# A change to a kernel

A Trainium2 kernel in raw Bass. Each change is traced through the code before it is run; then its result is given, and at the end why.

## The inputs

From the reference program:

~~~python
D_MODEL = 1024
BATCH = 1
SEQ = 1024
DEPTH = 2
ML_HEADS = 4
ML_DK = 64
ML_DV = 128
ML_CHUNK = 64
CONV_K = 4
GLA_HEADS = 4
GLA_DK = 64
GLA_DV = 128
GLA_CHUNK = 64
GLA_LOWRANK = 16
GLA_TAU = 16.0
ML_QK_W = ML_HEADS * ML_DK
ML_V_W = ML_HEADS * ML_DV
GLA_QK_W = GLA_HEADS * GLA_DK
GLA_V_W = GLA_HEADS * GLA_DV
AB_SPLITS = (2 * ML_QK_W, ML_V_W, ML_V_W, ML_HEADS, ML_HEADS, GLA_QK_W, GLA_QK_W, GLA_V_W, GLA_V_W, GLA_LOWRANK)
AB_IN = sum(AB_SPLITS)
AB_OUT = ML_V_W + GLA_V_W
SWA_Q_HEADS = 16
SWA_KV_HEADS = 2
SWA_HEAD_DIM = 64
SWA_GROUP = SWA_Q_HEADS // SWA_KV_HEADS
WINDOW = 128
ROT_DIM = SWA_HEAD_DIM // 4
ROPE_THETA = 500000.0
QKV_W = (SWA_Q_HEADS + 2 * SWA_KV_HEADS) * SWA_HEAD_DIM
N_GROUPS = 4
EXPERTS_PER_GROUP = 8
N_EXPERTS = N_GROUPS * EXPERTS_PER_GROUP
TOP_K = 2
D_FF_EXPERT = 512
MOE_BLOCK = 128
EPS = 1e-6
kernel_name = "hybrid_mlstm_gla_swa_hmoe"
F32 = jnp.float32
~~~

The reference program's inputs, by name, type and shape:

~~~text
x: float32 [1, 1024, 1024]
positions: int32 [1, 1024]
mix_norm: float32 [2, 1024]
ffn_norm: float32 [2, 1024]
final_norm: float32 [1024]
ab_w_in: float32 [1, 1024, 3096]
ab_conv_w: float32 [1, 4, 512]
ab_conv_b: float32 [1, 512]
ml_igate_b: float32 [1, 4]
ml_fgate_b: float32 [1, 4]
ml_head_norm: float32 [1, 512]
gla_w_lr_up: float32 [1, 16, 256]
gla_gate_b: float32 [1, 256]
gla_head_norm: float32 [1, 512]
ab_w_out: float32 [1, 1024, 1024]
swa_w_qkv: float32 [1, 1024, 1280]
swa_b_qkv: float32 [1, 1280]
swa_sinks: float32 [1, 16]
swa_w_o: float32 [1, 1024, 1024]
swa_b_o: float32 [1, 1024]
router_group_w: float32 [2, 1024, 4]
router_group_b: float32 [2, 4]
router_expert_w: float32 [2, 1024, 32]
router_expert_b: float32 [2, 32]
expert_w_gate: float32 [2, 32, 1024, 512]
expert_w_up: float32 [2, 32, 1024, 512]
expert_w_down: float32 [2, 32, 512, 1024]
~~~

## The kernel

This version passes the check below. Parts that the changes do not touch are left out, as marked.

~~~python
from contextlib import ExitStack
import concourse.bass as bass
from concourse import mybir
F32 = mybir.dt.float32
F32R = mybir.dt.float32r
I32 = mybir.dt.int32
U32 = mybir.dt.uint32
ALU = mybir.AluOpType
ACT = mybir.ActivationFunctionType
AX = mybir.AxisListType
ds = bass.ds
P = 128
BANK = 512
# ... lines 14 to 20 left out
Q_HEADS, KV_HEADS, HEAD_DIM, WINDOW = 16, 2, 64, 128
# ... lines 22 to 67 left out
        self.both, self.before = (exact[:, at:at + 128].rearrange("p (t e) -> p t e", t=4) for at in (768, 896))
# ... lines 69 to 91 left out
        last = v.tensor_scalar(R.before[:, 0], R.hot[:, 0, 0], 0.0, None, ALU.mult)
    else:
        last = v.tensor_tensor(R.before[:, t % 4], R.before[:, (t - 1) % 4].bitcast(F32), R.both[:, (t - 1) % 4].bitcast(F32), ALU.add)
# ... lines 95 to 111 left out
        last = v.scalar_tensor_tensor(R.block_hot[:, k], bc(c["iota"][:, 0:LEVELS], 2, N_EXPERTS), R.level[:, k:k + 1], bc(R.valued[:, k], 1, LEVELS), ALU.is_equal, ALU.mult)
# ... lines 113 to 120 left out
        last = mm(entered, R.slot_hot[:, k], R.block_hot[:, k].rearrange("p l n -> p (l n)"), start=(k == 0), stop=(k == 1))
# ... lines 122 to 153 left out
def experts(nc, keeper, c, A, layer, R, logits, weight, u_rows, y_rows, raw, raw_ready, over, after, ahead):
# ... lines 155 to 159 left out
    with ExitStack() as ctx:
# ... lines 161 to 171 left out
        (last_hi, last_lo), hot = split_tensor(mem, "last", [P, 1024]), mem.sb("hot", [P, 8, P], F32R)
# ... lines 173 to 254 left out
        def tensor(pe):
            pe.sem_inc(unit_done, SPLIT)
            pe.sem_inc(hid_turned_s, 1)
            def turn_x(e, j, pair):
                pe.wait_ge(gathered[j], 16 * pair + 16)
                for k in range(8):
                    last = nc.tensor.transpose(x_turned[:, k], x_rows[j][:, k * P:(k + 1) * P], c["ident"][:])
# ... lines 262 to 287 left out
            def turn_hid(e):
                pe.wait_ge(hid_ready, e + 2)
                for k in range(4):
                    last = nc.tensor.transpose(hid_turned[:, k], hid[:, k * P:(k + 1) * P], c["ident"][:])
# ... lines 292 to 300 left out
            for k in range(24):
                nc.tensor.transpose(x_turned[:, k % 4], c["ident"][:], c["ident"][:])
            pe.wait_ge(gathered[0], 16)
            for half in range(2):
                for k in range(4 * half, 4 * half + 4):
                    last = nc.tensor.transpose(x_turned[:, k], x_rows[0][:, k * P:(k + 1) * P], c["ident"][:])
# ... lines 307 to 328 left out
            for k in range(14):
                nc.tensor.transpose(x_turned[:, k % 4], c["ident"][:], c["ident"][:])
            down_of(E - 1, (last_pair, 6))
        def scalar(act):
            def make_hi(unit):
                act.wait_ge(raw_ready[raw_slot(unit)], loaded_count(unit))
                act.wait_ge(unit_done, number(unit) + 1)
                nc.scalar.activation(split[split_slot(unit)][0][:], raw[raw_slot(unit)][:], ACT.Copy).then_inc(hi_ready, 1)
            def x_high(e):
                act.wait_ge(x_turned_s, e + 1)
                nc.scalar.activation(x_hi[:], x_turned[:], ACT.Copy).then_inc(x_hi_s, 1)
# ... lines 340 to 343 left out
            def hid_high(e):
                act.wait_ge(hid_turned_s, e + 2)
                nc.scalar.activation(hid_hi[:], hid_turned[:], ACT.Copy).then_inc(hid_hi_s, 1)
            def copy_y(e, j, down_unit):
                act.wait_ge(unit_done, done_count(down_unit))
                act.wait_ge(y_free, e + 1)
                nc.scalar.activation(y[j][:], y_out[:], ACT.Copy).then_inc(y_copied, 1)
# ... lines 351 to 354 left out
            for half, (turned, done) in enumerate(((first_turned, first_hi), (x_turned_s, x_hi_s))):
                act.wait_ge(turned, 1)
                nc.scalar.activation(x_hi[:, 4 * half:4 * half + 4], x_turned[:, 4 * half:4 * half + 4], ACT.Copy).then_inc(done, 1)
# ... lines 358 to 387 left out
            for cols in row_halves:
                nc.scalar.activation(last_hi[:, cols], y_out[:, cols], ACT.Copy, scale=w_slot[:] if weighted else 1.0).then_inc(last_hi_made, 1)
# ... lines 390 to 392 left out
        def vector(dve):
# ... lines 394 to 441 left out
            if weighted:
                dve.drain()
                v.tensor_tensor(last_parts[:].rearrange("p (t n) -> p t n", t=8), bc(c["ident"][:], 1, 8), bc(w_last[:], 2, P), ALU.mult)\
# ... lines 445 to 486 left out
        def until_last_rows(engine, halves=2):
# ... lines 488 to 509 left out
def experts_over(nc, keeper, c, A, layer, R, u_rows, y_rows):
# ... lines 511 to 514 left out
    with ExitStack() as ctx:
# ... lines 516 to 527 left out
        def each_block(engine, body, first=None, last=None):
# ... lines 529 to 565 left out
        def tensor(pe):
            pe.sem_inc(s["y_made"], 1)
            def body(b, e):
                pe.wait_ge(s["gathered"], 16 * b + 16)
                for k in range(8):
                    last = nc.tensor.transpose(x_turned[:, k], x_rows[:, k * P:(k + 1) * P], c["ident"][:])
# ... lines 572 to 579 left out
                for k in range(4):
                    last = nc.tensor.transpose(hid_turned[:, k], hid[:, k * P:(k + 1) * P], c["ident"][:])
# ... lines 582 to 589 left out
        def scalar(act):
            def body(b, e):
# ... lines 592 to 595 left out
                nc.scalar.activation(y[:], y_out[:], ACT.Copy).then_inc(s["y_copied"], 1)
# ... lines 597 to 646 left out
def make_constants(nc, mem, A):
    c = {}
    for name, shape, dt in (
        ("ident", [P, P], F32), ("tri", [P, P], F32), ("tri_strict", [P, P], F32R), ("ones_exact", [P, P], F32R),
# ... lines 651 to 682 left out
def fill_patterns(nc, c, pool, router):
    for name, value in (("ident", 0.0), ("eps", EPS), ("ones_exact", 1.0), ("tri", 1.0), ("tri_gla", 1.0 / GLA_TAU),
# ... lines 685 to 691 left out
    for name, (pattern, step), op, fill in (
        ("ident", down, ALU.not_equal, 1.0), ("tri", up, ALU.is_ge, 0.0),
# ... lines 694 to 704 left out
    nc.gpsimd.tensor_tensor(c["tri_strict"][:], c["tri"][:], c["ident"][:], ALU.subtract)
# ... lines 706 to 712 left out
def layer0(nc, c, A, h, row_loads, const_loads, logits, router, gate_rows, u_rows, R, raw_ring, ring_ready, ahead):
    T, SLOTS, RAW, UNITS = 8, 3, 3, 9
    with ExitStack() as ctx:
# ... lines 716 to 772 left out
        bank = lambda n: pairs[n // 2][:, (n % 2) * BANK:(n % 2 + 1) * BANK]
# ... lines 774 to 791 left out
        names = ("rows_ready", "consts_ready", "filled", "by_channel_turned", "by_channel_made", "small_ready", "small_split", "rooted", "rows_made", "turned_u",
# ... lines 793 to 796 left out
                 "scored", "prob_made", "prob_turned", "prob_copied", "att_masked", "k_end_made", "k_turned", "k_rows_made", "k_end_copied",
                 "states_made", "s_odd_made", "s_even_made", "ml_made", "comb_made", "state_made", "gla_made", "gla_copied",
                 "ml_scaled", "shifts_made", "spread_done", "rstd_made", "rows_scaled", "rows_gated", "w_hi_made", "w_lo_made", "gain_ready", "router_ready",
                 "o_turned", "o_hi_made", "o_lo_made", "o_made", "h_made", "h_rooted", "r_rows_made", "r_turned", "r_cols_made", "r_done",
# ... lines 801 to 809 left out
        GATES, VALUES, N, GROUPS = 16, 32, 48, 24
# ... lines 811 to 814 left out
        with nc.Block() as block:
            @block.sync
            def _(sp):
# ... lines 818 to 867 left out
                for t in range(T):
# ... lines 869 to 877 left out
                    if t + 3 == T:
                        sp.wait_ge(s["gla_made"], T)
                        sp.wait_ge(s["prob_made"], T)
# ... lines 881 to 939 left out
            def _(pe):
                mm = nc.tensor.matmul
                pe.wait_ge(s["filled"], 1)
                def early_turns(n):
                    for k in range(n):
                        nc.tensor.transpose(bank(3)[:, (k % 4) * P:(k % 4 + 1) * P], c["ident"][:], c["ident"][:])
                def turn_x(t):
# ... lines 947 to 950 left out
                    for k in range(8):
                        last = nc.tensor.transpose(x_turned[t % 2][:, k], rows[t % 2][:, k * P:(k + 1) * P], c["ident"][:])
# ... lines 953 to 994 left out
                def turn_if():
                    pe.wait_ge(s["small_copied"], 4)
                    rows_ = slice(IF_HIGH, IF_LOW + 8)
                    for t in range(T):
                        last = nc.tensor.transpose(if_turned[:, t], small_cols[rows_, span(t)], c["ident"][rows_, rows_])
# ... lines 1000 to 1011 left out
                def spread_r(t):
# ... lines 1013 to 1015 left out
                    for head in range(4):
                        last = nc.tensor.transpose(bank(6 + t % 2)[:, span(head)], bc(r[:, t, head], 1, P), c["ident"][:])
# ... lines 1018 to 1034 left out
                def scores(t):
# ... lines 1036 to 1049 left out
                    last.then_inc(s["scored"], 1)
                def turn_keys(t):
# ... lines 1052 to 1056 left out
                    for a in range(2):
                        nc.tensor.transpose(C_[:, a * P:(a + 1) * P], qk[:, 2 + a, span(t)], c["ident"][:])
                    for a in range(2):
                        last = nc.tensor.transpose(C_[:, 256 + a * P:256 + (a + 1) * P], k_end[t % 2][:, a], c["ident"][:])
                    last.then_inc(s["k_turned"], 1)
                def turn_prob(t):
                    pe.wait_ge(s["prob_made"], t + 1)
                    pe.wait_ge(s["k_end_copied"], t + 1)
                    for j in range(4):
                        last = nc.tensor.transpose(C_[:, j * P:(j + 1) * P], prob[:, j * P:(j + 1) * P], c["ident"][:])
                    last.then_inc(s["prob_turned"], 1)
# ... lines 1068 to 1121 left out
                def turn_out(u, half):
# ... lines 1123 to 1138 left out
                    for k in range(4 * half, 4 * half + 4):
                        last = nc.tensor.transpose(out_bank(u, half)[:, (k % 4) * P:(k % 4 + 1) * P], h[:, u, k * P:(k + 1) * P], c["ident"][:])
# ... lines 1141 to 1161 left out
                def turn_rows(u, half):
# ... lines 1163 to 1172 left out
                    for k in range(4 * half, 4 * half + 4):
                        last = nc.tensor.transpose(row_bank(u, half)[:, (k % 4) * P:(k % 4 + 1) * P], h[:, u, k * P:(k + 1) * P], c["ident"][:])
# ... lines 1175 to 1249 left out
                def idle_turns(n):
                    for k in range(n):
                        nc.tensor.transpose(ODD[:, (k % 4) * P:(k % 4 + 1) * P], c["ident"][:], c["ident"][:])
# ... lines 1253 to 1291 left out
                nc.tensor.transpose(bank(0)[:, 0:60], channel_rows, c["ident"][0:60, 0:60]).then_inc(s["by_channel_turned"], 1)
# ... lines 1293 to 1332 left out
            def _(act):
# ... lines 1334 to 1342 left out
                def u_high(t):
                    act.wait_ge(s["turned_u"], t + 1)
                    a.activation(u_hi[:, t], x_turned[t % 2], ACT.Copy).then_inc(s["u_hi_made"], 1)
                def unit_high(i):
# ... lines 1347 to 1354 left out
                    a.activation(unit_hi[:, place(i)], raw[i % RAW][:], ACT.Copy, scale=c["mix_gain0"][:, i % 8:i % 8 + 1]).then_inc(s["unit_hi_made"], 1)
                def copy_small(half):
# ... lines 1357 to 1360 left out
                    for rows_ in (slice(0, LR_LOW + LOWRANK), slice(IF_HIGH, IF_LOW + 8)):
                        a.activation(small_cols[rows_, half * BANK:(half + 1) * BANK], x[rows_], ACT.Copy).then_inc(s["small_copied"], 1)
# ... lines 1363 to 1450 left out
                def copy_k_end(t):
# ... lines 1452 to 1454 left out
                    a.activation(k_end_rows[:], C_[:, 256:512], ACT.Copy).then_inc(s["k_end_copied"], 1)
                def copy_prob(t):
                    act.wait_ge(s["prob_turned"], t + 1)
                    if t >= 1:
                        act.wait_ge(s["ml_made"], t)
                    a.activation(prob_t[:], C_, ACT.Copy).then_inc(s["prob_copied"], 1)
                def w_high(k):
                    act.wait_ge(w_ready[k], 16)
                    a.activation(w_hi[:, k], w_raw[:, k], ACT.Copy, scale=c["y_gain"][:, k:k + 1]).then_inc(s["w_hi_made"], 1)
                def scale_ml(t):
                    act.wait_ge(s["comb_made"], t + 1)
                    for head in range(4):
                        x = value(t, 0, head * DV, (head + 1) * DV)
                        last = a.activation(x, x, ACT.Copy, scale=inv[:, t, head:head + 1], accum_out=mean[:, t, head:head + 1])
                    last.then_inc(s["ml_scaled"], 1)
                    act.drain()
                def copy_gla(t):
                    act.wait_ge(s["gla_made"], t + 1)
                    a.activation(value(t, 1, 0, BANK).rearrange("p (a o d) -> p o a d", a=2, o=2), gla_out, ACT.Copy).then_inc(s["gla_copied"], 1)
# ... lines 1474 to 1484 left out
                def scale_outputs(t):
                    act.wait_ge(s["rstd_made"], t + 1)
                    for mixer in range(2):
                        for head in range(4):
# ... lines 1489 to 1491 left out
                            else:
                                last = a.activation(x, x, ACT.Copy, scale=factor)
                    last.then_inc(s["rows_scaled"], 1)
                def out_high(u, half):
                    act.wait_ge(s["o_turned"], 2 * u + half + 1)
                    if half == (u >= MIXED) and u >= 1:
                        act.wait_ge(s["o_made"], 2 * u)
                    a.activation(o_hi[:, 4 * half:4 * half + 4], chunks(out_bank(u, half)), ACT.Copy).then_inc(s["o_hi_made"], 1)
# ... lines 1500 to 1504 left out
                def router_cols(u, half):
# ... lines 1506 to 1508 left out
                    a.activation(r_cols[:, 4 * half:4 * half + 4], chunks(row_bank(u, half)), ACT.Copy).then_inc(s["r_cols_made"], 1)
                def scale_last_rows():
# ... lines 1511 to 1513 left out
                    a.activation(rows_b, rows_b, ACT.Copy, scale=scale[:, T - 1:T]).then_inc(s["last_rows_scaled"], 1)
                copy_k_end(0)
                for t in range(T):
                    u, w = t - 2, t - 3
                    copy_prob(t)
                    if u >= 0:
                        out_high(u, 0)
                        out_high(u, 1)
# ... lines 1522 to 1545 left out
                out_high(T - 2, 0)
                out_high(T - 2, 1)
# ... lines 1548 to 1551 left out
                out_high(T - 1, 0)
                out_high(T - 1, 1)
# ... lines 1554 to 1560 left out
                for u in range(2):
                    act.wait_ge(ring_ready[u], 16)
                    a.activation(ahead.w_hi[u][:], raw_ring[u][:], ACT.Copy).then_inc(ahead.hi_ready, 1)
            @block.vector
            def _(dve):
# ... lines 1566 to 1738 left out
                def probabilities(t):
                    dve.wait_ge(s["scored"], t + 1)
                    dve.wait_ge(s["shift_made"], t + 1)
                    if t >= 1:
                        dve.wait_ge(s["prob_turned"], t)
# ... lines 1744 to 1746 left out
                    last.then_inc(s["prob_made"], 1)
# ... lines 1748 to 1797 left out
                def out_low(u, half):
                    part = slice(4 * half, 4 * half + 4)
                    dve.wait_ge(s["o_hi_made"], 2 * u + half + 1)
# ... lines 1801 to 1940 left out
def layer1(nc, keeper, before, c, A, h, weight, y_rows, logits, router, u_rows, R, raw_ring, ring_ready, S, ahead):
    n_q, n_kv, half = Q_HEADS * HEAD_DIM, KV_HEADS * HEAD_DIM, ROT // 2
    n_qk, n_heads = n_q + n_kv, Q_HEADS + KV_HEADS
    GROUPS, PER, T = 4, 4, 8
    LAST = GROUPS * T
    OUT = PER * HEAD_DIM
    W_O_HIGH_AT = {1: (0, 1), 2: (2, 3), 3: (4, 5), 4: (6, 7)}
    W_O_LOW_AT = {1: (0,), 2: (2,), 3: (4,), 4: (6,)}
    with ExitStack() as ctx:
# ... lines 1950 to 1952 left out
            first.sb("before", [P, 5 * 2048])
# ... lines 1954 to 1956 left out
            first.sb("before", [P, 4 * 2048])
# ... lines 1958 to 1985 left out
        cos, sin = (turning[:, (2 * n_heads + j * T) * half:(2 * n_heads + (j + 1) * T) * half].rearrange("p (t n) -> p t n", n=half) for j in range(2))
        half_sin, ang, turns = (mem.sb(x, [P, T, half]) for x in ("half_sin", "ang", "turns"))
        positions, pos = mem.sb("positions", [P, T], I32), mem.sb("pos", [P, T])
        root, scale, neg_sinks = mem.sb("root", [P, T]), mem.sb("scale", [P, T]), mem.sb("neg_sinks", [P, Q_HEADS])
        top, neg_top, total, sink_part = ([mem.sb(f"{x}{j}", [P, PER]) for j in range(3)] for x in ("top", "neg_top", "total", "sink_part"))
        newton = mem.sb("newton", [P, 1])
        inv = [mem.sb(f"inv{j}", [P, PER]) for j in range(3)]
        R.scratch(work[6][:], split_work[6][:], turning[:, 0:384])
        chunks = lambda x: x.rearrange("p (k n) -> p k n", k=8)
        heads4 = lambda x: x.rearrange("p (h b n) -> p h b n", h=PER, b=2)
        by_head = lambda x: x.rearrange("p (h n) -> p h n", h=PER)
        kv_high = [x.rearrange("p (k n) -> p k n", k=4) for x in (kv_first[:], split_work[1][:])]
        kv_hi, kv_lo = lambda k: kv_high[k // 4][:, k % 4], lambda k: kv_low[:, k]
        u_hi, u_lo = ([chunks(split_work[first + 2 * j][:]) for j in range(2)] for first in (3, 4))
        q_cols, prob_t = [chunks(work[j][:]) for j in range(2)], work[2][:]
        masked = [work[3][:, 0:BANK], work[3][:, BANK:], work[4][:, 0:BANK]]
        turned_at = lambda G: turned[:, PER * (G % 2):PER * (G % 2 + 1)]
        r_rows = [q[:, t + 2, 0:1024] for t in range(5)] + [raw_ring[4][:, 0:1024], late[:, 1], late[:, 2]]
        r_cols = chunks(bias_o)
        turned = mem.ps("turned", [P, 8, P])
        wide = [mem.ps(f"wide{j}", [P, 3 * BANK]) for j in range(2)]
        proj = [w[:, 0:2 * BANK] for w in wide]
        k_turn = [w[:, n_qk + n_kv:n_qk + n_kv + P] for w in wide]
        scores, out, product, Q_ = wide[0][:, 0:2 * BANK], wide[0][:, 2 * BANK:], wide[1][:, 0:2 * BANK], wide[1][:, 2 * BANK:]
        four = lambda x: x.rearrange("p (k n) -> p k n", k=4)
        row_bank = lambda u, half: Q_ if u < T - 2 else scores[:, half * BANK:(half + 1) * BANK]
        logits_at = lambda u: Q_[:, 0:ROUTED] if u < T - 2 else turned[:, 4 * (u - T + 2), 0:ROUTED]
        ranks_at = lambda t: Q_[:, 64:64 + N_EXPERTS] if t < T - 2 else out[:, 64:64 + N_EXPERTS] if t < T - 1 else turned[:, 0, 64:64 + N_EXPERTS]
        entered_at = lambda t: (out if t in (T - 3, T - 1) else Q_)[:, 128:128 + TABLE]
        counted = product[:, 0:N_EXPERTS]
# ... lines 2016 to 2022 stand in the diff
        w_ready, y_ready, stored = ([mem.sem(f"{n}{j}") for j in range(k)] for n, k in (("w_ready", 4), ("y_ready", 4), ("stored", 3)))
        w_in, w_o = A["swa_w_qkv"][0].rearrange("(k p) n -> p k n", p=P), A["swa_w_o"][0].rearrange("(k p) n -> p k n", p=P)
        import math
        import numpy as np
        part1 = 6.28125
        part2 = float(np.float32(math.floor((2 * math.pi - part1) * 2 ** 21) / 2 ** 21))
        part3 = 2 * math.pi - part1 - part2
        to_whole = 1.5 * 2.0 ** 23
        y = [[raw_ring[n][:, k * 1024:(k + 1) * 1024] for k in range(2)] for n in (4, 2, 3)]
        y.insert(1, [work[0][:], work[2][:]])
        y_slot = lambda t: 0 if t == 0 else 1 + (t - 1) % 3
        squares = lambda t: bias_o if t == 0 else y[y_slot(t)][0] if t < 4 else work[0][:]
        def w_high(act, u):
            act.wait_ge(w_ready[u], 16)
            before.until_last_unit(act, 4 + u // 2)
            for k in (2 * u, 2 * u + 1):
                last = nc.scalar.activation(w_hi[:, k], w_in_raw[u][:, k % 2], ACT.Copy, scale=c["mix_gain1"][:, k:k + 1])
            last.then_inc(s["w_hi_made"], 1)
        def w_low(dve, u):
            dve.wait_ge(s["w_hi_made"], u + 1)
            before.until_last_unit(dve, 6 + u // 2)
            for k in (2 * u, 2 * u + 1):
                last = nc.vector.scalar_tensor_tensor(w_lo[:, k], w_in_raw[u][:, k % 2], c["mix_gain1"][:, k:k + 1], w_hi[:, k].bitcast(F32), ALU.mult, ALU.subtract)
            last.then_inc(s["w_split"], 1)
        def sync_early(sp):
            sp.dma_start(positions[:], A["positions"][0].rearrange("(t p) -> p t", p=P), allow_slow_non_contiguous=True).then_inc(s["pos_ready"], 16)
        def until_first_tile(pool):
            pool.wait_ge(y_ready[0], 32)
        def scalar_early(act):
            a = nc.scalar
# ... lines 2053 to 2136 left out
        def gpsimd(pool):
# ... lines 2138 to 2140 left out
            def rotate(t):
# ... lines 2142 to 2154 left out
                pool.sem_inc(s["rotated"], 1)
# ... lines 2156 to 2204 left out
        def tensor(pe):
            def turn_first():
                for half, done, signal in ((0, "half_in", "half_turned"), (1, "combined", "u_turned")):
                    pe.wait_ge(s[done], 1)
                    for k in range(4 * half, 4 * half + 4):
                        last = nc.tensor.transpose(turned[:, k], h[:, 0, k * P:(k + 1) * P], c["ident"][:])
                    last.then_inc(s[signal], 1)
            def turn_u(t):
                pe.wait_ge(s["combined"], t + 1)
                pe.wait_ge(s["lo_made"], t)
                for k in range(8):
                    last = nc.tensor.transpose(turned[:, k], h[:, t, k * P:(k + 1) * P], c["ident"][:])
# ... lines 2217 to 2236 left out
            def project(t):
                j = t % 2
                if t >= 2:
                    pe.wait_ge(s["taken"], 2 * t - 2)
                    pe.wait_ge(s["keys_made"], t - 1)
# ... lines 2242 to 2253 left out
                if t >= 1:
                    turn_k(t - 1, k_turn[(t - 1) % 2])
# ... lines 2256 to 2261 left out
            def turn_first_queries():
                pe.wait_ge(s["lo_made"], T)
                for k in range(8):
                    last = nc.tensor.transpose(turned[:, k], q[:, 0, k * P:(k + 1) * P], c["ident"][:])
                last.then_inc(s["q_turned"], 1)
            def turn_k(t, dst):
                pe.wait_ge(s["rotated"], t + 1)
                if t >= 2:
                    pe.wait_ge(s["keys_made"], t - 1)
                nc.tensor.transpose(dst, q[:, t, n_q:n_qk], c["ident"][:]).then_inc(s["k_turned"], 1)
            def score(G):
                n, g = G // GROUPS, G % GROUPS
                if G == 0:
                    pe.wait_ge(s["taken"], 2 * (T - 1))
                else:
                    pe.wait_ge(s["masked_made"], G)
                if n == 0:
                    pe.wait_ge(s["q_copied"], 1)
                else:
                    pe.wait_ge(s["q_next"], G - GROUPS + 1)
                pe.wait_ge(s["keys_made"], n + 1)
                blocks = range(0 if n else 1, 2)
                for i in range(2):
                    for odd in range(2):
                        part = slice(HEAD_DIM * odd, HEAD_DIM * (odd + 1))
                        at = (2 * odd + i) * 2 * P
                        last = nc.tensor.matmul(scores[:, at + blocks[0] * P:at + 2 * P], q_cols[n % 2][part, 2 * g + i], keys[part, g // 2, n + blocks[0]:n + 2],
                                                start=True, stop=True)
                last.then_inc(s["scored"], 1)
            def turn(G):
                pe.wait_ge(s["normed"], G + 1)
                if G == 0:
# ... lines 2294 to 2310 stand in the diff
                    else:
                        pe.wait_ge(s["own_made"], G + 1)
# ... lines 2313 to 2323 stand in the diff
                cols = slice(b * BANK, (b + 1) * BANK)
                for k in range(first, end):
                    if k % 2 == 0 and b == 0:
                        pe.wait_ge(s["o_lo_made"], GROUPS * u + k // 2 + 1)
                    if k == 0 and u >= 1:
                        pe.wait_ge(s["h_made"], 2 * u - 1 + b)
                    if u == 0 and b == 0:
                        if k == 0:
                            pe.wait_ge(s["taken"], 2 * T)
                        pe.wait_ge(s["w_split"], 5 + k // 2)
                        if k >= 1:
                            pe.wait_ge(s["odd_split"], (k + 1) // 2)
                    for n, (x, w) in enumerate(((hi, w_hi), (hi, w_lo), (lo, w_hi))):
                        last = nc.tensor.matmul(product[:, cols], x[:, k], w[:, k, cols], start=(k == 0 and n == 0), stop=(k == 7 and n == 2))
                    if k == 7:
                        last.then_inc(s["o_made"], 1)
            def turn_rows(u, half):
                pe.wait_ge(s["h_made"], 2 * u + half + 1)
                if u < T - 2:
                    if half == 1:
                        pe.wait_ge(s["r_cols_made"], 2 * u + 1)
                    elif u >= 1:
                        pe.wait_ge(s["logits_made"], u)
                    elif half == 0:
                        pe.wait_ge(s["keys_made"], T)
                elif u == T - 2:
                    pe.wait_ge(s["masked_made"], LAST)
                else:
                    pe.wait_ge(s["r_cols_made"], 2 * (T - 2) + half + 1)
                dst = row_bank(u, half)
                for k in range(4 * half, 4 * half + 4):
                    last = nc.tensor.transpose(dst[:, (k % 4) * P:(k % 4 + 1) * P], h[:, u, k * P:(k + 1) * P], c["ident"][:])
                last.then_inc(s["r_turned"], 1)
            def route_product(u, part=range(8)):
                if u == 0:
                    pe.wait_ge(s["router_scaled"], 1)
                if u == T - 2:
                    pe.wait_ge(s["own_made"], LAST)
# ... lines 2362 to 2370 left out
            def enter(t):
                pe.wait_ge(s["marked"], t + 1)
                if t == T - 3:
                    pe.wait_ge(s["o_lo_made"], LAST)
                    pe.wait_ge(s["q_next"], LAST - GROUPS)
# ... lines 2376 to 2379 left out
            def idle_turns(n):
                for k in range(n):
                    nc.tensor.transpose(product[:, BANK + (k % 4) * P:BANK + (k % 4 + 1) * P], c["ident"][:], c["ident"][:])
# ... lines 2383 to 2420 left out
                count()
                idle_turns(14)
                enter(b)
                idle_turns(18)
            spare = wide[1][:, 2 * BANK:]
            def early_turns(n):
                for k in range(n):
                    nc.tensor.transpose(spare[:, (k % 4) * P:(k % 4 + 1) * P], c["ident"][:], c["ident"][:])
            early_turns(10)
            last_rows(0)
            early_turns(20)
            turn_first()
            for t in range(T - 1):
                project(t)
            turn_first_queries()
            pe.wait_ge(s["taken"], 2 * (T - 1) - 2)
            pe.wait_ge(s["keys_made"], T - 2)
            make_kv(T - 1, "kv_last_made")
            score(0)
            project_last(0, 2)
            turn_k(T - 2, k_turn[0])
            score(1)
            project_last(2, 4)
            for n in range(T):
                for g in range(GROUPS):
                    G = GROUPS * n + g
                    if 1 < G < LAST - 2:
                        score(G + 2)
                    between(n, g, 0)
                    turn(G)
                    if n == 0:
# ... lines 2452 to 2461 stand in the diff
            def root_of(t):
                act.wait_ge(s["combined"], t + 1)
                if t >= 4:
                    act.wait_ge(s["combined"], T)
                a.activation(squares(t), h[:, t], ACT.Square, accum_out=c["sums"][:, t:t + 1])
                act.drain()
                a.activation(root[:, t:t + 1], c["sums"][:, t:t + 1], ACT.Sqrt, bias=c["eps"][:], scale=1.0 / 1024).then_inc(s["rooted"], 1)
            def u_high(t):
                act.wait_ge(s["u_turned"], t + 1)
                if t >= 2:
                    act.wait_ge(s["qkv_made"], t - 1)
                a.activation(u_hi[t % 2], turned[:], ACT.Copy).then_inc(s["hi_made"], 1)
            def w_o_high(k):
                act.wait_ge(w_ready[k // 2], 32)
                a.activation(w_hi[:, k], w_raw[:, k], ACT.Copy).then_inc(s["w_hi_made"], 1)
            def exponents(G):
                j = G % 3
                act.wait_ge(s["tops_made"], G + 1)
                for i in range(PER):
                    own = by_head(masked[j])[:, i]
                    a.activation(own, own, ACT.Exp, bias=neg_top[j][:, i:i + 1], scale=HEAD_DIM ** -0.5, accum_out=total[j][:, i:i + 1])
                a.activation(sink_part[j][:], sink_part[j][:], ACT.Exp).then_inc(s["prob_made"], 1)
            def norms(G):
                j = G % 3
                act.wait_ge(s["inv_made"], G + 1)
                for i in range(PER):
                    own = by_head(masked[j])[:, i]
                    last = a.activation(own, own, ACT.Copy, scale=inv[j][:, i:i + 1])
                last.then_inc(s["normed"], 1)
            def copy_own(G):
                act.wait_ge(s["scored"], G + 1)
                act.wait_ge(s["prob_turned"], G - 2)
                a.activation(by_head(masked[G % 3]), heads4(scores)[:, :, 1], ACT.Copy).then_inc(s["own_copied"], 1)
            def out_high(G):
                n, g = G // GROUPS, G % GROUPS
                act.wait_ge(s["out_ready"], G + 1)
                if n >= 2 and g == 0:
                    act.wait_ge(s["o_made"], 2 * (n - 1))
                a.activation(o_halves[n % 2][0][:, 2 * g:2 * g + 2], out[:, 0:2 * P].rearrange("p (k q) -> p k q", k=2), ACT.Copy).then_inc(s["o_hi_made"], 1)
            def next_queries(G):
# ... lines 2502 to 2508 stand in the diff
            def router_cols(u, half):
                act.wait_ge(s["r_turned"], 2 * u + half + 1)
                if u == 0 and half == 0:
                    act.wait_ge(s["h_biased"], T)
                elif half == 0:
                    act.wait_ge(s["r_made"], u)
                a.activation(r_cols[:, 4 * half:4 * half + 4], four(row_bank(u, half)), ACT.Copy).then_inc(s["r_cols_made"], 1)
            def scale_last_rows():
                rows_b = chunks(r_rows[T - 1])[:, :, 0:64]
                act.wait_ge(s["last_gained"], 1)
                act.wait_ge(s["h_scaled"], T)
                a.activation(rows_b, rows_b, ACT.Copy, scale=scale[:, T - 1:T]).then_inc(s["last_rows_scaled"], 1)
            w_high(act, 2)
            for half, done, signal in ((0, "half_turned", "half_hi"), (1, "u_turned", "hi_made")):
                part = slice(4 * half, 4 * half + 4)
                act.wait_ge(s[done], 1)
                a.activation(u_hi[0][:, part], turned[:, part], ACT.Copy).then_inc(s[signal], 1)
            w_high(act, 3)
            act.wait_ge(s["kv_ready"], 16)
            for k in range(8):
                last = a.activation(kv_hi(k), w_kv[:, k], ACT.Copy, scale=c["mix_gain1"][:, k:k + 1])
            last.then_inc(s["kv_hi_made"], 1)
            root_of(0)
            for t in range(1, T):
                root_of(t)
                u_high(t)
            act.wait_ge(s["q_turned"], 1)
            a.activation(q_cols[0], turned[:], ACT.Copy).then_inc(s["q_copied"], 1)
            exponents(0)
            norms(0)
            exponents(1)
            for G in range(LAST):
                g, w = G % GROUPS, G // GROUPS - 2
                if 1 < G < LAST - 2:
                    copy_own(G + 2)
                if w >= 0 and g < 2:
                    router_cols(w, g)
                if G < LAST - 1:
# ... lines 2547 to 2555 stand in the diff
                    h_squares(w)
                if G in W_O_HIGH_AT:
                    w_o_high(W_O_HIGH_AT[G][1])
            for u in (T - 2, T - 1):
                router_cols(u, 0)
                h_squares(u)
                act.drain()
                a.activation(root[:, u:u + 1], c["sums"][:, u:u + 1], ACT.Sqrt, bias=c["eps"][:], scale=1.0 / 1024).then_inc(s["h_rooted"], 1)
                router_cols(u, 1)
            scale_last_rows()
            act.wait_ge(s["o_made"], 2 * T)
            for u in range(2):
                act.wait_ge(ring_ready[u], 16)
                a.activation(ahead.w_hi[u][:], raw_ring[u][:], ACT.Copy).then_inc(ahead.hi_ready, 1)
        def vector(dve):
            v = nc.vector
            def cosines():
                dve.wait_ge(s["sines"], 1)
                v.tensor_tensor(cos[:], half_sin[:], half_sin[:], ALU.mult)
                dve.drain()
                v.tensor_scalar(cos[:], cos[:], -2.0, 1.0, ALU.mult, ALU.add)
                dve.drain()
                dve.sem_inc(s["tables"], 1)
            def rows_in(t):
                j = y_slot(t)
                dve.wait_ge(y_ready[j], 32 * ((t - 1) // 3 + 1) if t else 32)
                v.scalar_tensor_tensor(h[:, t], y[j][0], weight[:, 0, t:t + 1], h[:, t], ALU.mult, ALU.add)
                dve.drain()
                v.scalar_tensor_tensor(h[:, t], y[j][1], weight[:, 1, t:t + 1], h[:, t], ALU.mult, ALU.add).then_inc(s["rows_in" if t == 0 else "combined"], 1)
            def last_in():
# ... lines 2586 to 2617 left out
            def store_keys(t, src):
# ... lines 2619 to 2622 left out
                last.then_inc(s["keys_made"], 1)
            def mask(G):
                g, j = G % GROUPS, G % 3
                if G < GROUPS:
                    dve.wait_ge(s["scored"], G + 1)
                    if G >= 3:
                        dve.wait_ge(s["prob_turned"], G - 2)
                    v.scalar_tensor_tensor(by_head(masked[j]), bc(c["tri_strict"][:].bitcast(F32), 1, PER), NEG, heads4(scores)[:, :, 1], ALU.mult, ALU.add)\
                        .then_inc(s["masked_made"], 1)
                else:
                    dve.wait_ge(s["own_copied"], G - GROUPS + 1)
                    v.copy_predicated(by_head(masked[j]), bc(c["tri_strict"][:].bitcast(U32), 1, PER), heads4(scores)[:, :, 0]).then_inc(s["masked_made"], 1)
                dve.drain()
                v.tensor_reduce(top[j][:], by_head(masked[j]), AX.X, ALU.max)
                dve.drain()
                ordered = lambda x: x[:, PER * g:PER * (g + 1)].rearrange("p (i o) -> p o i", o=2)
                pairs = lambda x: x[:].rearrange("p (o i) -> p o i", o=2)
                v.scalar_tensor_tensor(pairs(neg_top[j]), pairs(top[j]), -HEAD_DIM ** -0.5, ordered(neg_sinks), ALU.mult, ALU.min)
                dve.drain()
                v.tensor_tensor(pairs(sink_part[j]), ordered(c["sinks"]), pairs(neg_top[j]), ALU.add).then_inc(s["tops_made"], 1)
            def denominators(G):
                j = G % 3
                dve.wait_ge(s["prob_made"], G + 1)
                v.tensor_tensor(inv[j][:], total[j][:], sink_part[j][:], ALU.add)
                dve.drain()
                v.reciprocal(inv[j][:], inv[j][:]).then_inc(s["inv_made"], 1)
            def band_probs(G):
                dve.wait_ge(s["prob_turned"], G + 1)
                if G >= 1:
                    dve.wait_ge(s["out_ready"], G)
                for b in range(0 if G >= GROUPS else 1, 2):
                    v.tensor_tensor(by_head(prob_t[:, b * BANK:(b + 1) * BANK]), turned_at(G), bc(c["band"][:, b], 1, PER), ALU.mult).then_inc(s["own_made" if b else "prev_made"], 1)
# ... lines 2655 to 2664 stand in the diff
                dve.wait_ge(s["o_made"], 2 * u + b + 1)
                dve.wait_ge(s["h_biased"], u + 1)
                v.tensor_tensor(h[:, u, part], h[:, u, part], product[:, part], ALU.add).then_inc(s["h_made"], 1)
            def late_scale(u):
                dve.wait_ge(s["h_rooted"], u - T + 3)
                v.reciprocal(scale[:, u:u + 1], root[:, u:u + 1]).then_inc(s["h_scaled"], 1)
                dve.drain()
            by_chunk = lambda x: x.rearrange("p (q k) -> p k q", k=8)
            def normed_rows(u):
                if u == 0:
                    dve.wait_ge(s["gain_ready"], 16)
                in_rows = lambda x: x.rearrange("p (q k) -> p q k", k=8)
                dve.wait_ge(s["h_scaled"], u + 1)
                v.scalar_tensor_tensor(r_rows[u].rearrange("p (k q) -> p q k", k=8), in_rows(h[:, u]), scale[:, u:u + 1], in_rows(row_a[:, 0:1024]), ALU.mult, ALU.mult)\
                    .then_inc(s["r_rows_made"], 1)
            def gain_last_rows():
                v.tensor_tensor(chunks(r_rows[T - 1])[:, :, 0:64], by_chunk(h[:, T - 1])[:, :, 0:64], by_chunk(row_a[:, 0:1024])[:, :, 0:64], ALU.mult)\
                    .then_inc(s["last_gained"], 1)
            def norm_last_rows():
                v.scalar_tensor_tensor(chunks(r_rows[T - 1])[:, :, 64:P], by_chunk(h[:, T - 1])[:, :, 64:P], scale[:, T - 1:T], by_chunk(row_a[:, 0:1024])[:, :, 64:P],
                                       ALU.mult, ALU.mult).then_inc(s["r_rows_made"], 1)
            def take_logits(u, t_ranked, t_entered):
                dve.wait_ge(s["r_made"], u + 1)
                dve.wait_ge(s["h_scaled"], u + 1)
                if t_ranked >= 0:
                    dve.wait_ge(s["ranked"], t_ranked + 1)
                if t_entered >= 0:
                    dve.wait_ge(s["entered"], t_entered + 1)
                last = v.scalar_tensor_tensor(logits[:, u], logits_at(u), scale[:, u:u + 1], c["router_b"][:, 1], ALU.mult, ALU.add)
                if t_ranked >= 0:
                    last = take_ranks(v, R, t_ranked, ranks_at(t_ranked))
# ... lines 2696 to 2720 left out
            dve.wait_ge(s["kv_hi_made"], 1)
            for k in range(4):
                last = v.scalar_tensor_tensor(kv_lo(k), w_kv[:, k], c["mix_gain1"][:, k:k + 1], kv_hi(k).bitcast(F32), ALU.mult, ALU.subtract)
            last.then_inc(s["kv_lo_made"], 1)
            for t in range(T):
                if t >= 1:
                    take_qkv(t - 1)
                if t + 1 < T:
                    u_low(t + 1)
                if 2 * t + 2 < T:
                    rows_in(2 * t + 2)
                scale_of(t)
                if 1 <= t < T - 1:
                    store_keys(t - 1, k_turn[(t - 1) % 2])
                if 2 * t + 3 < T:
                    rows_in(2 * t + 3)
            mask(0)
            store_keys(T - 2, k_turn[0])
            mask(1)
            denominators(0)
            for G in range(LAST):
                n, g = G // GROUPS, G % GROUPS
                u, w = n - 1, n - 2
                if G == 0:
                    denominators(1)
                band_probs(G)
                if 0 < G < LAST - 1:
                    denominators(G + 1)
                if G == 3:
                    take_qkv(T - 1)
                if G < LAST - 2:
# ... lines 2752 to 2758 stand in the diff
                    if w >= 1:
                        choose_two(w - 1)
                if g == 1 and w >= 0:
                    normed_rows(w)
                if g == 2 and u >= 0:
                    residual(u, 0)
                    if w >= 0:
                        take_logits(w, w - 1, w - 2)
                    if 1 <= w < T - 3:
                        mark_slots(v, dve, c, R, w - 1)
                if g == 3 and w >= 0:
                    if 1 <= w < T - 3:
                        mark_hot(v, dve, c, R, w - 1, s["marked"])
                    choose_one(w)
                for k in W_O_LOW_AT.get(G, ()):
                    w_o_low(k)
            a, b = T - 2, T - 1
            choose_two(a - 1)
            residual(a, 1)
            out_low(LAST - 1)
            mark(a - 2)
            late_scale(a)
            normed_rows(a)
            dve.wait_ge(s["entered"], a - 1)
            ranks_of(a - 1)
            entries_of(a - 2)
            mark(a - 1)
            residual(b, 0)
            take_logits(a, -1, -1)
            choose_one(a)
            choose_two(a)
# ... lines 2790 to 2808 left out
    S.sync, S.gpsimd, S.tensor, S.scalar, S.vector, S.sync_early, S.scalar_early, S.vector_early = sync, gpsimd, tensor, scalar, vector, sync_early, scalar_early, vector_early
    S.until_first_tile = until_first_tile
def finish(nc, keeper, before, c, A, h, weight, y_rows, out, S):
    T, ACC, both = 8, 4, (2, 4, 6)
    with ExitStack() as ctx:
# ... lines 2814 to 2839 left out
        def tensor(pe):
            mm = nc.tensor.matmul
            def rows(t):
                if t == 0:
                    for k in range(14):
                        at = BANK + (k % 4) * P
                        nc.tensor.transpose(acc[3][:, at:at + P], c["ident"][:], c["ident"][:])
# ... lines 2847 to 2861 left out
        def scalar_early(act):
            before.until_last_unit(act, 5)
            for t in range(T):
                for k in (0, 1) if t in both else (1,):
                    last = nc.scalar.activation(diag[:, t, k], c["ident"][:], ACT.Copy, scale=weight[:, k, t:t + 1])
# ... lines 2867 to 2877 left out
        def vector(dve):
# ... lines 2879 to 2886 left out
            def normed(t):
# ... lines 2888 to 2896 left out
            for t in range(T):
# ... lines 2898 to 2901 left out
                normed(t)
    S.sync, S.gpsimd, S.tensor, S.scalar, S.vector, S.sync_early, S.scalar_early, S.vector_early = sync, gpsimd, tensor, scalar, vector, sync_early, scalar_early, vector_early
# ... lines 2904 to 2947 left out
~~~

## The check

Each version is built for the chip and then run in the instruction-level simulator with its race detector on. The run must end, and the outputs must be finite and agree with the reference within bounds. A version can fail by a data race, a semaphore race, a deadlock, NaN or inf, wrong values, a read of memory that it has not written, or a refusal by the build. The simulator fills memory that was never written with NaN and refuses most reads of bytes that still belong to an earlier tile.

## Change 1, to the kernel above

~~~diff
--- before.py
+++ after.py
@@ -2016,7 +2016,7 @@
         names = ("pos_ready", "bias_ready", "bias_o_ready", "kv_ready", "router_ready", "gain_ready", "reduced", "sines", "tables",
                  "rows_in", "last_in", "half_in", "half_turned", "half_hi", "half_lo", "combined", "rooted", "u_turned", "hi_made", "lo_made", "kv_hi_made", "kv_lo_made", "w_hi_made", "w_split", "odd_split",
                  "qkv_made", "kv_last_made", "w_used", "taken", "rotated", "h_biased", "k_turned", "keys_made", "q_turned", "q_copied",
-                 "scored", "own_copied", "masked_made", "tops_made", "prob_made", "inv_made", "normed", "prob_turned", "prev_made", "own_made", "out_ready", "q_next",
+                 "queries_turned", "scored", "own_copied", "masked_made", "tops_made", "prob_made", "inv_made", "normed", "prob_turned", "prev_made", "own_made", "out_ready", "q_next",
                  "o_hi_made", "o_lo_made", "o_made", "h_made", "h_squared", "h_rooted", "h_scaled", "r_rows_made", "r_turned", "r_cols_made",
                  "r_made", "router_scaled", "last_gained", "last_rows_scaled", "logits_made", "chosen", "ranked", "marked", "entered", "counted")
         s = {n: mem.sem(n) for n in names}
@@ -2294,17 +2294,28 @@
                     pe.wait_ge(s["q_copied"], 1)
                 if G > 1:
                     pe.wait_ge(s["own_made"], G - 1)
+                if 0 < G <= LAST - GROUPS:
+                    pe.wait_ge(s["q_next"], G)
                 for i in range(PER):
                     last = nc.tensor.transpose(turned_at(G)[:, i], by_head(masked[G % 3])[:, i], c["ident"][:])
                 last.then_inc(s["prob_turned"], 1)
+                n, g = G // GROUPS, G % GROUPS
+                if n < T - 1:
+                    if G == 0:
+                        pe.wait_ge(s["q_copied"], 1)
+                    else:
+                        pe.wait_ge(s["own_made"], G)
+                    pe.wait_ge(s["rotated"], n + 2)
+                    for i in range(2):
+                        last = nc.tensor.transpose(turned_at(G + 1)[:, i], q[:, n + 1, (2 * g + i) * P:(2 * g + i + 1) * P],
+                                                   c["ident"][:])
+                    last.then_inc(s["queries_turned"], 1)
             def weigh(G):
                 n, g = G // GROUPS, G % GROUPS
                 if G == 0:
                     pe.wait_ge(s["keys_made"], T - 1)
                 else:
                     pe.wait_ge(s["o_lo_made"], G)
-                    if G <= LAST - GROUPS:
-                        pe.wait_ge(s["q_next"], G)
                 for b in range(0 if n else 1, 2):
                     if b == 0:
                         pe.wait_ge(s["prev_made"], G - GROUPS + 1)
@@ -2313,11 +2324,6 @@
                     for odd in range(2):
                         last = nc.tensor.matmul(out[HEAD_DIM * odd:HEAD_DIM * (odd + 1), 0:2 * P], vals[:, n + b - 1, (g // 2) * HEAD_DIM:(g // 2 + 1) * HEAD_DIM],
                                                 prob_t[:, (PER * b + 2 * odd) * P:(PER * b + 2 * odd + 2) * P], start=(b == 0 or n == 0), stop=(b == 1))
-                if n < T - 1:
-                    pe.wait_ge(s["rotated"], n + 2)
-                    for i in range(2):
-                        last = nc.tensor.transpose(out[:, OUT + i * P:OUT + (i + 1) * P], q[:, n + 1, (2 * g + i) * P:(2 * g + i + 1) * P],
-                                                   c["ident"][:])
                 last.then_inc(s["out_ready"], 1)
             def project_out(u, b, first, end):
                 hi, lo = o_halves[u % 2]
@@ -2452,10 +2458,10 @@
                         if G < 2:
                             score(G + 2)
                         project_last(4 + G, 5 + G)
+                    if G == 6:
+                        turn_k(T - 1, k_turn[1])
                     between(n, g, 1)
                     weigh(G)
-                    if G == 5:
-                        turn_k(T - 1, k_turn[1])
             after_attention()
         def scalar(act):
             a = nc.scalar
@@ -2502,7 +2508,8 @@
                 n, g = G // GROUPS, G % GROUPS
                 if G == 0:
                     act.wait_ge(s["kv_last_made"], 1)
-                a.activation(q_cols[(n + 1) % 2][:, 2 * g:2 * g + 2], out[:, OUT:BANK].rearrange("p (k q) -> p k q", k=2), ACT.Copy).then_inc(s["q_next"], 1)
+                act.wait_ge(s["queries_turned"], G + 1)
+                a.activation(q_cols[(n + 1) % 2][:, 2 * g:2 * g + 2], turned_at(G + 1)[:, 0:2], ACT.Copy).then_inc(s["q_next"], 1)
             def h_squares(u):
                 act.wait_ge(s["h_made"], 2 * u + 2)
                 a.activation(r_rows[u] if u + 1 < T else work[0][:], h[:, u], ACT.Square, accum_out=c["sums"][:, u:u + 1]).then_inc(s["h_squared"], 1)
@@ -2547,9 +2554,9 @@
                     norms(G + 1)
                 if G in W_O_HIGH_AT:
                     w_o_high(W_O_HIGH_AT[G][0])
-                out_high(G)
                 if G < LAST - GROUPS:
                     next_queries(G)
+                out_high(G)
                 if G < LAST - 2:
                     exponents(G + 2)
                 if w >= 0 and g == 0:
@@ -2655,10 +2662,7 @@
             def out_low(G):
                 n, g = G // GROUPS, G % GROUPS
                 hi, lo = o_halves[n % 2]
-                if n < T - 1:
-                    dve.wait_ge(s["q_next"], G + 1)
-                else:
-                    dve.wait_ge(s["o_hi_made"], G + 1)
+                dve.wait_ge(s["o_hi_made"], G + 1)
                 v.tensor_tensor(lo[:, 2 * g:2 * g + 2], out[:, 0:2 * P].rearrange("p (k q) -> p k q", k=2), hi[:, 2 * g:2 * g + 2].bitcast(F32), ALU.subtract).then_inc(s["o_lo_made"], 1)
             def residual(u, b):
                 part = slice(b * BANK, (b + 1) * BANK)
@@ -2752,7 +2756,7 @@
                     mask(G + 2)
                 if G < LAST - 1:
                     out_low(G)
-                if G == 5:
+                if G == 6:
                     store_keys(T - 1, k_turn[1])
                 if g == 0 and w >= 0:
                     residual(w, 1)
~~~

### Trace

1. Hunks in order.
 - Names: `"queries_turned"` is a new semaphore.
 - `turn(G)`: new wait `q_next >= G` for 0 < G <= 28. After the probability transposes, two query transposes go into `turned_at(G + 1)[:, 0:2]`, then `queries_turned` is incremented.
 - `weigh(G)`: the `q_next` wait and the query transposes into `out[:, OUT...]` are removed; `out_ready` now sits on the matmul.
 - `turn_k(T - 1, k_turn[1])` moves from after `weigh(5)` to before `weigh(6)`.
 - `next_queries` waits on `queries_turned` and reads `turned_at(G + 1)`; it now runs before `out_high`.
 - `out_low` always waits `o_hi_made`.
 - `store_keys(T - 1)` moves from G = 5 to G = 6.

2. Banks. `turned` is [P, 8, P] fp32, 4096 bytes, two banks: G even uses chunks 0-3, G odd chunks 4-7. `out` is the third bank of `wide[0]`, and `Q_` the third of `wide[1]`. With n_q = 1024 and n_kv = 128, `k_turn` starts at 1280, so `k_turn[0]` is in `out` at 256:384 and `k_turn[1]` in `Q_` at 256:384. No PSUM is added. Source and destination of the new copy are both [P, 2, P], with PE writing PSUM and ScalarE reading it, which is legal.

3. Can the query transposes overwrite probabilities still being read? At G = 0 they write bank 1 after `q_copied >= 1`, which follows the copy of all of `turned`. At G = 1 they write bank 0, which `band_probs(0)` reads; `own_made >= 1` is its last increment. At G = 10 they write bank 1, last read by `band_probs(9)`; `own_made >= 10` covers both its parts, because `own_made` is on b = 1 and VectorE is strict FIFO. At G = 27, bank 0 and `own_made >= 27`. For G >= 28 the branch `n < T - 1` is false.

4. Can `turn(G)` overwrite queries still unread? `turn(1)` writes bank 1, where `turn(0)` put queries; `q_next >= 1` is `next_queries(0)`. `turn(11)` waits 11 and `turn(28)` waits 28, the last of 28 increments. `turn(29)` writes bank 1, whose last queries came from `turn(26)` and were consumed before `turn(27)`. Every query write has its reader waited for.

5. Do two engines meet in one bank? The Trainium skill's PSUM page makes any two engines on the same bank and quadrant an error, reads included. `next_queries(G)` reads bank (G+1)%2 while `band_probs(G)` reads bank G%2. `band_probs(G - 1)` was finished before the queries were written, by the `own_made` wait. `band_probs(G + 1)` needs `prob_turned >= G + 2`, and `turn(G + 1)` waited for `q_next >= G + 1` first. The readers of one bank are chained through PE.

6. The `out` bank after the removed waits. `weigh(G)` waits `o_lo_made >= G`. `out_low(G - 1)` reads `out` after `o_hi_made >= G`, so ScalarE's `out_high(G - 1)` is done too. `next_queries` no longer reads `out`, so the removed `q_next` wait in `weigh` guarded nothing else there. At the start, `k_turn[0]` is read by `store_keys(T - 2)`; `weigh(0)` keeps `keys_made >= T - 1`. `enter(5)`, which uses `out`, waits `o_lo_made >= LAST`.

7. `q_cols` and `q`. `next_queries(4)` overwrites `q_cols[0]` chunks 0:2, read by `score(0)`. `queries_turned >= 5` completes after `score(0)`; the TensorE page states that matmuls complete in program order. `score(8)`, issued at G = 6, waits `q_next >= 5`, which is that write. At G = 0, `q_cols[1]` is guarded as before by `kv_last_made`. `rotated >= n + 2` still precedes the reads of `q[:, n + 1]`. `h_squares(0)` writes `q[:, 2]` from n = 2 on, after `next_queries(7)` in ScalarE's own order and hence after the transposes for n = 1.

8. Deadlock over the earlier `q_next` wait? `turn(1)` needs `normed >= 2` and `q_next >= 1`. ScalarE at G = 0 does `norms(1)`, then `next_queries(0)`, needing `queries_turned >= 1` from `turn(0)`, already issued. VectorE supplies `inv_made >= 2` by `denominators(1)` before `band_probs(0)`. In the middle, `turn(10)` needs `next_queries(9)`; what stands in front of it is `router_cols(0, 1)` and `norms(10)`. `normed >= 11` already required both, so only `w_o_high` is newly in front of a `turn`.

9. Does `w_o_high` close a cycle? It sits before `next_queries` at G = 1, 2, 3, 4 with chunks 0, 2, 4, 6, waiting for `w_ready[0..3]`. The DMA waits behind `w_ready` are left out. By chunk, `project_last` has finished 0-3 in the prologue, 4 at G = 0, 5 at G = 1, 6 at G = 2 and 7 at G = 3. `turn(4)` needs chunks 4 and 5, and `turn(5)` needs 6 and 7. Each is already issued on PE. A chunk-wise release closes no cycle.

10. Query transposes against the rest of VectorE: `turn(G)` needs `own_made >= G`, so `band_probs(G - 1)` needs `out_ready >= G - 1`, which is `weigh(G - 2)`. That is behind `turn(G)` on PE. `out_low(G)` needs `out_high(G)`, which follows `next_queries(G)`; that needs `turn(G)`, and `norms(G + 1)` in front of it needs `denominators(G + 1)`, which VectorE runs before `out_low(G)`. No loop.

11. Moved key turn. At G = 6 PE turns k into `Q_` with `rotated >= 8`; `take_qkv(T - 1)` was at G = 3 in VectorE. VectorE runs `out_low(6)`, then `store_keys(T - 1)`, then `residual(0, 0)`. `turn_k` precedes `weigh(6)` on PE, so `k_turned` is not held back. Could `between` at G = 6 hold `turn_rows(0, 0)`, which waits `keys_made >= T`? It also waits `h_made >= 1`, and `residual(0, 0)` comes after `out_low(6)` and so after `weigh(6)`; a position before `weigh(6)` would already have hung the passing version. It lies later, when `h_made >= 1` implies the key store. `score(28)` needs `keys_made >= 8` only at G = 26.

12. The counts of `queries_turned` are 28 increments against waits 1 to 28, from one engine in order. The total of semaphores is not formable from the printed lines; growth is one.

13. The riskiest new access is the query transpose into the other `turned` bank. It is closed by `own_made >= G` (`q_copied` at G = 0) before it and `q_next >= G + 1` before the next `turn`. The residual risk is in the unprinted `w_ready` releases. The forecast is a pass.

Verdict before the run: it passes the check (chance of passing: 88 in 100).

### Result

The version passed the check. It also gave the right result on a Trainium2 chip.

## Why change 1 passed

A near version failed with a data race:

~~~text
PsumBankConflict: PSUM bank conflict (core 0): PE WRITE(l1_wide0) and the earlier Activation READ(l1_wide0) both use PSUM bank 4, partitions 0-31, and nothing orders them: the earlier instruction is Activation instruction #798 and engine PE is only synchronized with Activation instructions through #793.
Prior Instruction I-9193 : ACT Activation wait:S[l1_queries_turned]>=1 out=[dt.float32@l1_work4_set:[[1024, 128], [1, 256]]] in=[dt.float32@l1_wide0_set+1280:[[1536, 128], [1, 256]], 0, 1, 0] func=ActivationFunctionType.Copy  update:S[l1_q_next]++1
[cut]
~~~

From that version to this one:

~~~diff
--- before.py
+++ after.py
@@ -2295,4 +2295,6 @@
                 if G > 1:
                     pe.wait_ge(s["own_made"], G - 1)
+                if 0 < G <= LAST - GROUPS:
+                    pe.wait_ge(s["q_next"], G)
                 for i in range(PER):
                     last = nc.tensor.transpose(turned_at(G)[:, i], by_head(masked[G % 3])[:, i], c["ident"][:])
@@ -2301,15 +2303,17 @@
                 if n < T - 1:
                     if G == 0:
-                        pe.wait_ge(s["keys_made"], T - 1)
+                        pe.wait_ge(s["q_copied"], 1)
                     else:
-                        pe.wait_ge(s["q_next"], G)
+                        pe.wait_ge(s["own_made"], G)
                     pe.wait_ge(s["rotated"], n + 2)
                     for i in range(2):
-                        last = nc.tensor.transpose(out[:, OUT + i * P:OUT + (i + 1) * P], q[:, n + 1, (2 * g + i) * P:(2 * g + i + 1) * P],
+                        last = nc.tensor.transpose(turned_at(G + 1)[:, i], q[:, n + 1, (2 * g + i) * P:(2 * g + i + 1) * P],
                                                    c["ident"][:])
                     last.then_inc(s["queries_turned"], 1)
             def weigh(G):
                 n, g = G // GROUPS, G % GROUPS
-                if G > 0:
+                if G == 0:
+                    pe.wait_ge(s["keys_made"], T - 1)
+                else:
                     pe.wait_ge(s["o_lo_made"], G)
                 for b in range(0 if n else 1, 2):
@@ -2506,5 +2510,5 @@
                     act.wait_ge(s["kv_last_made"], 1)
                 act.wait_ge(s["queries_turned"], G + 1)
-                a.activation(q_cols[(n + 1) % 2][:, 2 * g:2 * g + 2], out[:, OUT:BANK].rearrange("p (k q) -> p k q", k=2), ACT.Copy).then_inc(s["q_next"], 1)
+                a.activation(q_cols[(n + 1) % 2][:, 2 * g:2 * g + 2], turned_at(G + 1)[:, 0:2], ACT.Copy).then_inc(s["q_next"], 1)
             def h_squares(u):
                 act.wait_ge(s["h_made"], 2 * u + 2)
~~~

The easiest place to break is a PSUM bank shared by a PE write and a ScalarE read. The Trainium skill's PSUM page forbids two engines in one bank and quadrant, even at different columns.

Here `turn(G)` puts the queries in `turned_at(G + 1)[:, 0:2]`. For G >= 1, `pe.wait_ge(s["own_made"], G)` ensures `band_probs(G - 1)` has read that bank; G = 0 uses `q_copied`. PE next writes that bank in `turn(G + 1)`, and `pe.wait_ge(s["q_next"], G)` at its head (value G + 1 there) waits for `next_queries(G)`. Meanwhile `weigh(G)` writes `out`, which `next_queries` no longer reads.

The near version transposed the queries into `out[:, OUT + i * P:...]`. The reader in its message waits `S[l1_queries_turned]>=1`, reads `l1_wide0` from column 1280 (1024 + 256) and increments `q_next`: that is `next_queries(0)`. The PE write is not named; likely it is the matmul of `weigh(0)` into `out[..., 0:2 * P]`, same bank, other columns. That version first waited on `q_next` for this read before the next query transposes, after `weigh`. PE was therefore ordered only through #793, not #798.

The bank rule comes from the skill page and the message; the closing waits come from the code.

The trace in hindsight. The forecast was right. Steps 3 to 6 decided it: both waits around the `turned` banks, and `out` freed of the query read.

Step 8 is incomplete: "what stands in front of it is `router_cols(0, 1)` and `norms(10)`" omits `copy_own(11)`, which comes first at G = 9. It also precedes `norms(10)`, so `normed >= 11` covers it.

Step 10 is false: "That is behind `turn(G)` on PE". `weigh(G - 2)` is issued ahead of `turn(G)`, which is why no loop arises.

Step 9 rested on left-out `w_ready` releases. Step 11 inferred the place of `turn_rows(0, 0)` inside the left-out `between`. The run shows neither hangs.

To carry over. When a PE result moves to another PSUM bank and its semaphore is split off, check that PE waits for the reader before its next write anywhere in that bank, including a matmul to other columns.
